# A change to a kernel

A Trainium2 kernel in raw Bass. Each change is traced through the code before it is run; then its result is given, and at the end why.

## The inputs

From the reference program:

~~~python
D_MODEL = 1024
BATCH = 1
SEQ = 256
DEPTH = 1
MEM_LEN = 256
POOL_WINDOWS = (2, 4, 8, 16)
POOL_GROUPS = 4
POOL_GROUP_DIM = D_MODEL // 8
POOL_DIM = POOL_GROUPS * POOL_GROUP_DIM
MLA_HEADS = 8
QK_NOPE_DIM = 128
QK_ROPE_DIM = 64
V_HEAD_DIM = 128
Q_LORA_RANK = 384
KV_LORA_RANK = 256
MLA_V_DIM = MLA_HEADS * V_HEAD_DIM
ROPE_THETA = 10000.0
Q_BLOCK = 128
XATTN_HEADS = 4
XATTN_HEAD_DIM = 128
XATTN_DIM = XATTN_HEADS * XATTN_HEAD_DIM
N_BRANCHES = 3
IN_SPLIT_SIZES = (POOL_DIM, Q_LORA_RANK, KV_LORA_RANK, QK_ROPE_DIM, XATTN_DIM, N_BRANCHES * D_MODEL)
D_IN = sum(IN_SPLIT_SIZES)
N_GROUPS = 4
EXPERTS_PER_GROUP = 8
N_EXPERTS = N_GROUPS * EXPERTS_PER_GROUP
TOP_K = 2
D_EXPERT = D_MODEL // 4
MOE_BLOCK = 128
RMS_EPS = 1e-6
NEG_INF = -1e30
N_HEADS = 16
HEAD_DIM = D_MODEL // N_HEADS
N_MIXERS = 2
CHUNK = 64
LEFT_CHUNKS = 8
BAND = (LEFT_CHUNKS + 1) * CHUNK
REL_CLIP = 128
N_REL = (CHUNK - 1) + REL_CLIP + 1
N_A_LAYERS = (DEPTH + N_MIXERS - 1) // N_MIXERS
def setup_inputs(seed=0):
    out = dict(first_inputs(seed))
    for name, value in second_inputs(seed + 1).items():
        if name != "x":
            out[name + "_2"] = value
    return out
def setup_inputs(seed=0):
    import zlib
    import numpy as np
    out = dict(_drawn_inputs(seed))
    spreads = {}
    factors = {'gate_b': 3.337,
     'mem_norm_g': 2.777,
     'b_router_group': 8.0,
     'b_router_expert': 2.71,
     'g_post_mix_2': 3.501,
     'g_pre_ffn_2': 3.595,
     'g_post_ffn_2': 4.84}
    for name, (base, spread) in spreads.items():
        noise = np.random.default_rng([zlib.crc32(name.encode()), seed]).standard_normal(out[name].shape)
        drawn = base * np.exp(spread * noise) if base else spread * noise
        out[name] = __import__('jax').numpy.asarray(drawn.astype(out[name].dtype))
    for name, factor in factors.items():
        out[name] = (out[name] * factor).astype(out[name].dtype)
    return out
~~~

## The kernel

This version passes the check below. Parts that the changes do not touch are left out, as marked.

~~~python
from contextlib import ExitStack
import numpy as np
import concourse.bass as bass
from concourse import mybir
F = mybir.dt.float32
FR = mybir.dt.float32r
I32 = mybir.dt.int32
ALU = mybir.AluOpType
ACT = mybir.ActivationFunctionType
AX = mybir.AxisListType.X
P = 128
RAW = 8
DENSE = 5
EXT = 10
BIG = 4
PIECES = 4
AHEAD = 3
FILL_X = 2
# ... lines 19 to 25 stand in the diff
CAP = 32
NEG = -1.0e30
EPS = 1e-6
MAGIC = 12582912.0
ABSENT = 3.0e38
TAKEN = 2.0e38
PI_IN = 3.1415925
TWO_PI_1 = 6.28125
TWO_PI_2 = float(np.float32(2 * np.pi - 6.28125))
TWO_PI_3 = float(2 * np.pi - 6.28125 - float(np.float32(2 * np.pi - 6.28125)))
G_MIX, G_MEM, G_Q, G_KV, G_POOL, G_MIX2, G_FFN2, G_ROUTE, G_FIN, G_EXP, G_END = np.cumsum([0, 8, 8, 3, 2, 4, 8, 8, 8, 8, 8]).tolist()
C_ID, C_G, C_TRI, C_ONE, C_MASK, C_IOTA, C_RANK, C_INVF, C_END = np.cumsum([0, 128, G_END, 128, 1, 256, 32, 4, 32]).tolist()
RMS = {n: 8 * i for i, n in enumerate(("mem", "x", "q", "kv", "h2", "fin", "pre", "o", "ffn", "out"))}
def shape_constants():
    c = np.zeros((P, C_END), np.float32)
    c[:, C_ID:C_ID + P] = np.eye(P)
    c[:, C_TRI:C_TRI + P] = np.triu(np.ones((P, P)), 1)
    c[:, C_ONE] = 1.0
    causal = np.where(np.tril(np.ones((P, P))) > 0, 0.0, NEG)
    c[:, C_MASK + P:C_MASK + 2 * P] = causal
    c[:, C_IOTA:C_IOTA + CAP] = np.arange(CAP)
    c[:, C_RANK:C_RANK + 4] = 4 - np.arange(4)
    c[:, C_INVF:C_INVF + 32] = (np.float32(1.0) / (np.float32(10000.0) ** (np.arange(0, 64, 2, dtype=np.float32) / np.float32(64)))).astype(np.float32)
    pool = np.zeros((4, 256, 256), np.float32)
    for g, w in enumerate((2, 4, 8, 16)):
        for s in range(256):
            n = min(s + 1, w)
            pool[g, s + 1 - n:s + 1, s] = np.float32(1.0) / np.float32(n)
            pool[g, s, s] -= 1.0
    pool = np.ascontiguousarray(pool.reshape(4, 2, P, 256).transpose(2, 1, 0, 3)).reshape(P, 2048)
    return c, pool
class Points:
    def __init__(self, semaphore):
        self.semaphore, self.sems, self.value, self.real = semaphore, {}, {}, False
        self.begin()
    def begin(self):
        self.count, self.latest = {}, None
    def up(self, name, *key):
        if name not in self.sems:
            self.sems[name] = self.semaphore("p_" + name.replace(" ", "_"))
        n = self.count[name] = self.count.get(name, 0) + 1
        assert self.real or (name, key) not in self.value, (name, key)
        self.value[name, key] = n
        self.latest = (self.sems[name], n)
        return self.sems[name], 1
    def at(self, name, *key):
        return (self.sems[name], self.value[name, key]) if self.real else (None, 1)
    def own(self):
        return self.latest
class Counting:
    engine = None
    def nothing(self, *args, **named):
        return self
    wait_ge = then_inc = matmul = transpose = copy = activation = tensor_copy = tensor_tensor = nothing
    tensor_scalar = scalar_tensor_tensor = tensor_reduce = tensor_tensor_reduce = reciprocal = memset = nothing
    max = match_replace = dma_start = value_load = nothing
class Piece:
    def __init__(self, unit, first, rows, k0, last):
        self.unit, self.first, self.rows, self.k0, self.last = unit, first, rows, k0, last
class Weights:
    def __init__(self):
        self.units, self.pieces, self.run, self.raws, self.key, self.total = [], [], {}, {}, {}, {}
        self.dense_end = self.expert_end = None
    def split(self, key, *srcs, k0=0, total=None):
        self.run.setdefault(key, [])
        self.total[key] = total or sum(s.shape[1] for s in srcs)
        for src in srcs:
            k, n = src.shape[1], int(np.prod(src.shape[2:]))
            per = max(1, 1024 // n)
            for a in range(0, k, per):
                rows = min(per, k - a)
                self.run[key].append(len(self.pieces))
                self.pieces.append(Piece(len(self.units), a, rows, k0, k0 + rows == self.total[key]))
                k0 += rows
            self.units.append((src, (k, n), True))
    def whole(self, key, src):
        self.raws[key], self.key[len(self.units)] = len(self.units), key
        self.units.append((src, tuple(src.shape[1:]), False))
    def plan(self):
        freed = [u for u in range(self.dense_end) if self.units[u][2]]
        self.slot, self.before, self.nth = [0] * self.dense_end, [None] * self.dense_end, []
        for n, u in enumerate(freed):
            self.slot[u] = n % DENSE
            self.before[u] = freed[n - DENSE] if n >= DENSE else None
        apart = [u for u in range(self.dense_end) if not self.units[u][2]]
        for n, u in enumerate(apart):
            self.slot[u] = DENSE + n
        left = [(self.slot[u], u) for u in freed[-DENSE:]]
        uses = [max(q for q in range(self.dense_pieces) if q % PIECES // 2 == z) for z in range(2)]
        self.half_first = uses.index(min(uses))
        self.half_use = min(uses)
        near, far = ([(RAW + z, None) for z in (h, 2 + h)] for h in (self.half_first, 1 - self.half_first))
        ring = ([(RAW - 1, None)] + [(self.slot[u], u) for u in apart] + [(RAW + EXT + z, None) for z in (1, 2, 3)]
                + [(RAW + z, None) for z in (8, 9)] + left[:1] + [(RAW + EXT + BIG, None)]
                + [(RAW + z, None) for z in (6, 7)] + left[1:] + near + [(RAW + z, None) for z in (4, 5)] + far
                + [(RAW + EXT, None), (RAW + EXT + BIG + 1, None)])
        order = [ring[n % len(ring)][0] for n in range(self.expert_end - self.dense_end)]
        held = dict(ring)
        for n, m in ((-14, -4), (-13, -3)):
            order[n], order[m] = order[m], order[n]
        for u, z in zip(range(self.dense_end, self.expert_end), order):
            self.slot.append(z)
            self.before.append(held[z])
            held[z] = u
        left = [u for u in range(self.expert_end - len(ring), self.expert_end) if self.slot[u] < RAW]
        for u in range(self.expert_end, len(self.units)):
            n = u - self.expert_end
            self.before.append(left[n] if n < RAW else u - RAW)
            self.slot.append(self.slot[self.before[u]])
# ... lines 135 to 140 stand in the diff
        self.final = {}
        for q, p in enumerate(self.pieces):
            self.final[p.unit] = q
    def laid(self):
        self.begin, parts, n = {}, [], 0
        for u, (src, _, _) in enumerate(self.units):
            if not self.dense_end <= u < self.expert_end:
                self.begin[u] = n
                parts.append(np.ascontiguousarray(src).reshape(-1))
                n += parts[-1].size
            elif u in self.halved:
                self.begin[u] = n
                parts.append(np.ascontiguousarray(src.reshape(P, 2, 1024).transpose(1, 0, 2)).reshape(-1))
                n += parts[-1].size
        return np.concatenate(parts)
def weights(a):
    wt = Weights()
    def tiles(w):
        return w.reshape(-1, P, w.shape[-1]).transpose(1, 0, 2)
    def rows4(w, c0, c1):
        v = tiles(w)[:, :, c0:c1]
        return [v[:, k:min(k + 4, v.shape[1])] for k in range(0, v.shape[1], 4)]
    w_in, w_mem_kv = a["w_in"], a["w_mem_kv"]
    first, *rest = rows4(w_mem_kv[0], 0, 512)
    wt.split(("mkv", 0), first[:, 0:2], first[:, 2:4], *(r[:, z:z + 2] for r in rest for z in (0, 2)))
    wt.split(("mkv", 1), *rows4(w_mem_kv[0], 512, 1024))
    wt.split("xq", *rows4(w_in[0], 1216, 1728))
    wt.split("qd", *rows4(w_in[0], 512, 896))
    wt.split("kvd", *rows4(w_in[0], 896, 1216))
    wt.split("pool", *rows4(w_in[0], 0, 512))
    uq = tiles(a["w_uq"][0]).reshape(P, -1, 8, 192)
    wt.split("uqr", uq[:, :, :, 128:192])
    wt.whole("poolc", a["cst_pool"].reshape(P, 8, -1))
    wt.whole("poolw", a["pool_w"][0].transpose(1, 0, 2))
    for z in range(2):
        wt.split(("uqn", z), uq[:, :, 4 * z:4 * z + 4, 0:128])
    for key in ("uk", "uv"):
        for z in range(2):
            wt.split((key, z), tiles(a[f"w_{key}"][0])[:, :, 512 * z:512 * z + 512])
    def gate(br, c):
        col = 1728 + 1024 * br + 512 * c
        wt.split(("gate", br, c), *rows4(w_in[0], col, col + 512))
    for br, w in ((0, a["w_br_pool"]), (2, a["w_br_mem"])):
        for c in range(2):
            gate(br, c)
            wt.split(("br", br, c), *rows4(w[0], 512 * c, 512 * c + 512))
    for c in range(2):
        gate(1, c)
    for c in range(2):
        wt.split(("br", 1, c), *rows4(a["w_br_mla"][0], 512 * c, 512 * c + 512))
    for k in (0, 4):
        for c in range(2):
            wt.split(("out", c), rows4(a["w_out"][0], 512 * c, 512 * c + 512)[k // 4], k0=k, total=8)
    wt.dense_end, wt.dense_pieces = len(wt.units), len(wt.pieces)
    for g in range(8):
        for key, w in (("eg", "w_gate_e"), ("eu", "w_up_e"), ("ed", "w_down_e")):
            for n in range(4 * g, 4 * g + 4):
                wt.whole((key, n), a[w][0, n].reshape(P, -1, a[w].shape[-1]))
    wt.expert_end = len(wt.units)
    for c in range(4):
        for n, key in enumerate("qkv"):
            col = 1024 * n + 256 * c
            w = tiles(a["w_qkv_2"][0])[:, :, col:col + 256]
            wt.split((key, c), *((w[:, 0:4], w[:, 4:8]) if (key, c) == ("q", 0) else (w,)))
    for k in range(0, 8, 2):
        wt.split(("o", k // 2), tiles(a["w_o_2"][0])[:, k:k + 2, :])
    for c in range(12):
        if c < 11:
            for key, w in (("fg", "w_gate_2"), ("fu", "w_up_2")):
                wt.split((key, c), tiles(a[w][0])[:, :, 256 * c:256 * c + 256])
        if c:
            wt.split(("fd", c - 1), tiles(a["w_down_2"][0, 256 * c - 256:256 * c, :]))
    wt.plan()
    return wt
def whole(steps):
    for _ in steps:
        pass
def beside(main, fill, n):
    for _ in main:
        for _ in range(n):
            next(fill, None)
def build(nc, wt, x, mem, positions, gate_b, w_gate_e, w_up_e, w_down_e, grow, w_route, b_route, rel_ext, cst, dense,
          out, force_general=False):
    with ExitStack() as ctx:
        program(nc, ctx, x, mem, positions, gate_b, grow, w_route, b_route, rel_ext, cst, out, wt, dense, w_gate_e, w_up_e,
                w_down_e, force_general)
def program(nc, ctx, x, mem, positions, gate_b, grow, w_route, b_route, rel_ext, cst, out, wt, dense,
            w_gate_e, w_up_e, w_down_e, force_general):
    def sb(name, shape, dt=F):
        return ctx.enter_context(nc.sbuf_tensor(name, shape, dt))
    def sem(name):
        return ctx.enter_context(nc.semaphore(name))
    points = Points(sem)
# ... lines 234 to 253 left out
    C = sb("C", [P, C_END])
# ... lines 255 to 273 left out
        return k[:, 0:4], k[:, 4:8]
    def mx(h):
        return st[:, 80 + 2 * (h % 4):82 + 2 * (h % 4)]
    def sums(h):
        c = 4 * (h % 4)
        return rt[:, c:c + 2], rt[:, c + 2:c + 4]
    xkT = big[:, 0:1024].rearrange("p (t n) -> p t n", t=4)
    xv = big[:, 1024:2048].rearrange("p (t n) -> p t n", t=2)
    xqT = big[:, 2048:3072].rearrange("p (t n) -> p t n", t=4)
    krT = [big[:, 4352 + 256 * a:4608 + 256 * a] for a in range(2)]
    qrT = big[:, 4864:5888].rearrange("p (t n) -> p t n", t=4)
    qnT = big[:, 5888:7936].rearrange("p (t n) -> p t n", t=8)
    knT = big[:, 7936:9984].rearrange("p (t n) -> p t n", t=8)
    vv = H
    lat = big[:, 5888:6656].rearrange("p (i n) -> p i n", i=2)
    kr = big[:, 6656:6912].rearrange("p (i n) -> p i n", i=2)
    lat2 = big[:, 6912:7424].rearrange("p (i n) -> p i n", i=2)
    square_ = big[:, 7424:7936]
    fr = [big[:, a:a + 64].rearrange("p (i c) -> p i c", i=2) for a in (8000, 8064, 8128)]
    L3 = [big[:, 8448 + 512 * z:8960 + 512 * z] for z in range(3)]
    merged = big[:, 0:2048].rearrange("p (i n) -> p i n", i=2)
    uu = big[:, 2048:3072].rearrange("p (i n) -> p i n", i=2)
    pT = gb[:, 0, :].rearrange("p (g n) -> p g n", g=4)
    gbt = [gb[:, 0, 0:512], gb[:, 0, 512:1024]]
    gts = [[gb[:, 1, 0:512], gb[:, 1, 512:1024]], [S[0], S[1]]]
    wr = junk[:, 512:800].rearrange("p (k n) -> p k n", k=8)
    brow = rt[:, 16:52]
    x1T = big[:, 512:2560].rearrange("p (t n) -> p t n", t=8)
    h2T = big[:, 5888:7936].rearrange("p (t n) -> p t n", t=8)
    XE = big[:, 0:1024].rearrange("p (t n) -> p t n", t=8)
    CM = big[:, 1024:1280]
    hot, weighed = big[:, 1280:1536], big[:, 1536:1792]
    last_weighed = big[:, 1280:1792]
    YE = [junk[:, 512 * c:512 * c + 512] for c in range(2)]
    MO = big[:, 3840:5888].rearrange("p (i n) -> p i n", i=2)
    MOT = ext[:, 9, :]
    AE = [S[0][:, 0:256], S[1][:, 0:256]]
    AT = [S[0][:, 256:512], S[1][:, 256:512]]
    YE7 = [junk[:, 256 * j:256 * j + 256] for j in range(4)]
    CM7 = [ext[:, 8, 256 * j:256 * j + 256] for j in range(4)]
    bias = big[:, 0:4096].rearrange("p (h n) -> p h n", h=16)
    qT = big[:, 4096:6144].rearrange("p (t n) -> p t n", t=8)
    kT = big[:, 6144:8192].rearrange("p (t n) -> p t n", t=8)
    ah = [frb[:, 512 * z:512 * z + 512].rearrange("p (k n) -> p k n", k=2) for z in range(2)]
    al = [frb[:, 1024 + 512 * z:1536 + 512 * z].rearrange("p (k n) -> p k n", k=2) for z in range(2)]
    R = rt[:, 64:584]
    def pair(a, n):
        return R[:, a:a + 2 * n].rearrange("p (i n) -> p i n", i=2)
    L, EM, M, W, PX, E32 = pair(0, 36), pair(72, 32), pair(136, 32), pair(200, 32), pair(264, 32), pair(328, 32)
    E4, OG, top, TT = pair(392, 4), pair(400, 4), pair(408, 8), pair(440, 32)
    g1, ng, gs, nm, tm_, sm = (pair(504 + 2 * n, 1) for n in range(6))
    gl, el = L[:, :, 0:4], L[:, :, 4:36]
    kept_W = E32
    tri, ones = C[:, C_TRI:C_TRI + P], C[:, C_ONE:C_ONE + 1].to_broadcast([P, P])
    AG = junk[:, 0:512].rearrange("p (k n) -> p k n", k=2)
    WC = S[0][:, 0:64].rearrange("p (i n) -> p i n", i=2)
    WD = S[0][:, 64:128].rearrange("p (i n) -> p i n", i=2)
    wg_, wu_, wd_ = raw[:, 5, :], raw[:, 6, :], raw[:, 7, :]
    wide_slots = [big[:, 1792 + 2048 * z:3840 + 2048 * z] for z in range(BIG)]
    def slot_view(u):
        z, (k, n) = wt.slot[u], wt.units[u][1]
        if z < RAW:
            v = raw[:, z, 0:k * n]
        elif z < RAW + EXT:
            v = ext[:, z - RAW, 0:k * n]
        else:
            v = (wide_slots + [t.rearrange("p a n -> p (a n)") for t in (gb, X)])[z - RAW - EXT][:, 0:k * n]
        return v.rearrange("p (k n) -> p k n", k=k)
    def halves(q):
        p = wt.pieces[q]
        n = wt.units[p.unit][1][1]
        return [t[:, q % PIECES, 0:p.rows * n].rearrange("p (k n) -> p k n", k=p.rows) for t in (wh, wl)]
    def piece_view(q):
        p = wt.pieces[q]
        return slot_view(p.unit)[:, p.first:p.first + p.rows, :]
    s_slot = [sem(f"s_slot{z}") for z in range(RAW + EXT + BIG + 2)]
    def landed(u):
        return s_slot[wt.slot[u]], wt.nth[u]
    def released(u):
        if wt.units[u][2]:
# ... lines 354 to 359 stand in the diff
        return s_load[name], 16 * n
    last = {key: run[-1] for key, run in wt.run.items()}
    LATE = wt.dense_pieces
    branches = [(br, c) for br in (0, 2, 1) for c in range(2)]
    f_go, f_w, f_t, f_h, f_g, f_s, f_a, f_y, f_end, f_done, f_m, f_back = (
        sem(n) for n in ("f_go", "f_w", "f_t", "f_h", "f_g", "f_s", "f_a", "f_y", "f_end", "f_done", "f_m", "f_back"))
    limit = -1 if force_general else CAP
    rr = rms("pre")[1][:, 2:4]
    krow = rt[:, 64:320]
    diag = rt[:, 320:576]
    under_split = {wt.key[u][0:1] + (wt.key[u][1] // 4,): u
                   for u in range(wt.expert_end) for z in range(4)
                   if wt.slot[u] == RAW + z and RAW + z not in wt.slot[u + 1:wt.expert_end]}
    def rows_at(place):
        b, half_ = place
        return bank[b][:, 256 * half_:256 * half_ + 256]
    def turned(k):
        return bank[4 + k // 2][:, 256 * (k % 2):256 * (k % 2) + 256]
    def copied(b):
        return "MOT act" if b < 6 else "MOT dve"
    def causal_parts(s):
        return s[:, 0:128], s[:, 128:384]
    def pooled(g):
        return at("taken", "poolc") if g == 3 else at("pooled", g)
    def mixed_at(h):
        return at("taken", "poolw") if h == 3 else at("mixed", h)
    def sync(e, real):
        def fetch(u):
            if wt.before[u] is not None:
                e.wait_ge(*released(wt.before[u]))
            k, n = wt.units[u][1][0], int(np.prod(wt.units[u][1][1:]))
            if u in wt.begin:
                src = dense[wt.begin[u]:wt.begin[u] + P * k * n].rearrange("(p m) -> p m", p=P)
            else:
                key, n_ = wt.key[u]
                src = {"eg": w_gate_e, "eu": w_up_e, "ed": w_down_e}[key][0, n_].rearrange("(p k) n -> p (k n)", p=P)
            e.dma_start(slot_view(u).rearrange("p k n -> p (k n)"), src).then_inc(s_slot[wt.slot[u]], 16)
        def fetch_halved():
            for a in range(2):
                for u in wt.halved:
                    e.wait_ge(*(released(wt.before[u]) if a else at("half taken")))
# ... lines 401 to 406 stand in the diff
            br, c = branches[n]
            if n == 0:
                e.wait_ge(*mixed_at(3))
            elif n > 1:
                e.wait_ge(*at("biased", n - 2, 1))
            if n == 4:
                e.wait_ge(*at("values", "m", 7))
                load("wr", wr, w_route.rearrange("p (k n) -> p k n", k=8))
            load(f"gate{n % 2}", gbt[n % 2], gate_b[0, br:br + 1, 512 * c:512 * c + 512].to_broadcast([P, 512]))
        xs, ov = (v.rearrange("a (i p) n -> p (a i) n", p=P) for v in (x, out))
        load("mem0", memory[:, 0], mem[0])
        load("ident", C[:, 0:C_TRI], cst[:, 0:C_TRI])
        for c in range(4):
            fetch(c)
            if c < 3:
                load(f"mem{c + 1}", memory[:, c + 1], mem[c + 1])
        fetch(4)
        load("x", X[:, :, :], xs)
        load("cst", C[:, C_TRI:C_END], cst[:, C_TRI:C_END])
        load("pos", posi[:, :], positions)
        load("br", brow, b_route.to_broadcast([P, 36]))
        def first_unit(*key):
            return wt.pieces[wt.run[key][0]].unit
        def expert(n):
            if n == 3:
                e.wait_ge(*at("values", "m", 7))
            if n == 6:
                e.wait_ge(*at("piece", last["br", 2, 1]))
            if n == 9:
                e.wait_ge(*at("merged", 4, 1))
                e.wait_ge(*at("biased", 5, 1))
            if n == 10:
                e.wait_ge(*at("piece", last["br", 1, 1]))
            if n == 16:
                e.wait_ge(*at("piece", wt.half_use))
            if n == 18:
                e.wait_ge(*at("piece", last["out", 1]))
            if n == 22:
                e.wait_ge(*at("logits", 1))
            if n == 23:
                e.wait_ge(*at("h2", 1))
# ... lines 448 to 454 stand in the diff
            (("br", 1, 1), 1)))}
        expert_at = {first_unit(*key) + k: n for n, (key, k) in enumerate((
            (("uv", 0), 0), (("gate", 2, 0), 0), (("gate", 2, 0), 1), (("gate", 1, 1), 1), (("br", 1, 0), 0),
            (("br", 1, 0), 1), (("br", 1, 1), 1), (("out", 0), 0), (("out", 1), 2)))}
        for u in range(DENSE, wt.dense_end):
            if u in bias_at:
                gate_bias(bias_at[u])
            fetch(u)
            if u in expert_at:
                expert(expert_at[u])
        for n in range(9, wt.expert_end - wt.dense_end):
            expert(n)
        e.wait_ge(*at("counted"))
        flag_value = e.value_load(flag[0:1, 0:1], min_val=0, max_val=256)
        if real:
            with e.If(flag_value > limit):
                general_sync(e)
        for n in range(RAW):
            if n == 5:
                e.wait_ge(*released(max(u for u in range(wt.expert_end) if wt.slot[u] == RAW + EXT + BIG)))
                load("gfin", gb[:, 1, :], grow[0:1, :].to_broadcast([P, 1024]))
                load("pm", gb[:, 0, :], grow[1:2, :].to_broadcast([P, 1024]))
            fetch(wt.expert_end + n)
        e.wait_ge(*at("block 1", 1, 1))
        load("pf", gb[:, 1, :], grow[2:3, :].to_broadcast([P, 1024]))
        load("bias", bias, rel_ext)
        for u in range(wt.expert_end + RAW, len(wt.units)):
            fetch(u)
        for i in range(2):
            for c in range(2):
                cols = slice(512 * c, 512 * c + 512)
                e.wait_ge(*at("added", "out", i, c))
                load("out", ov[:, i, cols], X[:, i, cols])
        e.wait_ge(s_load["out"], 64)
    def general_sync(e):
        e.wait_ge(*at("combined", 6))
        with e.Fori(0, 32) as n:
            e.wait_ge(f_go, 1)
            e.sem_clear(f_go)
            e.dma_start(wg_, w_gate_e[0, bass.ds(n, 1)].rearrange("e (p k) n -> p (e k n)", p=P)).then_inc(f_w, 16)
            e.dma_start(wu_, w_up_e[0, bass.ds(n, 1)].rearrange("e (p k) n -> p (e k n)", p=P)).then_inc(f_w, 16)
            e.dma_start(wd_.rearrange("p (k n) -> p k n", k=2),
                        w_down_e[0, bass.ds(n, 1)].rearrange("e (k p) n -> p (e k) n", p=P)).then_inc(f_w, 16)
        e.wait_ge(f_go, 1)
    def tensor(e, real):
        tenant = {}
        def enter(b, *freed):
            if tenant.get(b):
                e.wait_ge(*at(*tenant[b]))
            tenant[b] = freed
        def warm(n, b, src=None):
            src = C if src is None else src
            enter(b)
            for _ in range(n):
                e.matmul(bank[b][:, 0:P], src[:, 0:P], src[:, 0:P], start=True, stop=True)
        def turn(name, src, nt, banks, ready, freed="lo", only=None):
            n = 0
            for a in range(0, nt, 4) if only is None else only:
                for i in range(2):
                    k = min(4, nt - a)
                    b = banks[n]
                    n += 1
                    enter(b, freed, name, a, i)
                    for point in ready[i]:
                        e.wait_ge(*point)
                    for j in range(k):
                        t = e.transpose(bank[b][:, P * j:P * j + P], src[:, i, P * (a + j):P * (a + j) + P], ident)
                    t.then_inc(*up("turn", name, a, i))
        def turn_tiles(name, src, table, tiles, ready):
            for k in tiles:
                enter(table[k][0], "lo", name, k)
            for i in range(2):
                e.wait_ge(*ready[i])
                for k in tiles:
                    t = e.transpose(rows_at(table[k])[:, P * i:P * i + P], src[:, i, P * k:P * k + P], ident)
            t.then_inc(*up("turn", name, tiles[0]))
        def spread(name, b):
            enter(b, name, 0)
            e.wait_ge(*at("diag", name))
            for i in range(2):
# ... lines 535 to 540 left out
        def tokens(key, d, y, freed, ready=(), later=()):
            yh, yl = y
            cols = wt.units[wt.pieces[wt.run[key][0]].unit][1][1]
            for q in wt.run[key]:
# ... lines 545 to 551 left out
                order = [(kk, i) for kk in range(p.rows) for i in range(2)]
                for kk, i in sorted(order, key=lambda s: s[1]) if p.last else order:
                    if (p.k0 + kk, i) == (0, 1):
                        enter(2 * d + 1, *freed, 1)
                    k, sl = p.k0 + kk, slice(P * i, P * i + P)
                    t = two_term(bank[2 * d + i][:, 0:cols], ((yh[:, k, sl], h[:, kk]), (yl[:, k, sl], h[:, kk]),
                                                              (yh[:, k, sl], l[:, kk])), k == 0, k == wt.total[key] - 1)
                    if p.last and (kk, i) == (p.rows - 1, 0):
# ... lines 560 to 562 left out
        def features(key, b0, y, freed, ready=(), later=(), row=None):
            yh, yl = y
            m = wt.units[wt.pieces[wt.run[key][0]].unit][1][1] // P
            for q in wt.run[key]:
# ... lines 567 to 571 left out
                for kk in range(p.rows):
                    if row:
                        e.wait_ge(*at(*row, p.k0 + kk))
                    for j in range(m):
                        k, sl = p.k0 + kk, slice(P * j, P * j + P)
                        if k == 0 and j % 2 == 0:
                            enter(b0 + j // 2, *freed, j // 2)
                        t = two_term(bank[b0 + j // 2][:, 256 * (j % 2):256 * (j % 2) + 256],
                                     ((h[:, kk, sl], yh[:, k]), (h[:, kk, sl], yl[:, k]), (l[:, kk, sl], yh[:, k])),
# ... lines 581 to 583 left out
        def joint(key, banks, freed, row=None, aside=None):
            for q in wt.run[key]:
# ... lines 586 to 588 left out
                for kk in range(p.rows):
                    k = p.k0 + kk
# ... lines 591 to 595 left out
                    for j, b in enumerate(banks):
                        if k == 0:
                            enter(b, *freed, j)
                        e.matmul(bank[b][:, :], h[:, kk, cols[j]], hT_both[:, k], start=(k == 0), stop=(k == 7),
                                 skip_group_check=True)
                    for j, b in enumerate(banks):
                        t = e.matmul(bank[b][:, 0:256], l[:, kk, cols[j]], hT[0][:, k], start=False, stop=(k == 7),
# ... lines 603 to 627 left out
        def memory_keys(c):
# ... lines 629 to 631 left out
            for n, (w, y) in enumerate(((h, mT[0]), (h, mT[1]), (l, mT[0]))):
                if n == 2:
                    e.wait_ge(*at("wl", q))
                for kk in range(2):
                    k = 2 * c + kk
                    if n < 2:
                        e.wait_ge(*at(("hi", "lo")[n], "mem", k))
                    for j in range(4):
                        if n == k == j % 2 == 0:
                            enter(j // 2, "kept xk", j // 2)
                        t = e.matmul(bank[j // 2][:, 256 * (j % 2):256 * (j % 2) + 256], w[:, kk, P * j:P * j + P], y[:, k],
# ... lines 643 to 647 left out
        warm(WARM[0], 4, gb[:, 0, :])
        e.wait_ge(*have("ident"))
        turn_memory(0)
        warm(WARM[1], 0)
# ... lines 652 to 717 left out
        def pooling():
            yield from tokens("pool", 1, hT, ("kept", "u"))
            for g in range(5):
                if g < 4:
                    enter(4 + g % 2, "kept", "pT", g)
                    if g == 0:
                        e.wait_ge(*landed(wt.raws["poolc"]))
                    w = slot_view(wt.raws["poolc"])
# ... lines 726 to 731 left out
                if g:
# ... lines 733 to 736 left out
                    if h == 0:
                        e.wait_ge(*landed(wt.raws["poolw"]))
                    e.matmul(bank[6 + h % 2][:, 0:256], slot_view(wt.raws["poolw"])[:, h, :],
# ... lines 740 to 768 left out
        causal = (0, 128, 256)
        mid = middle()
        mixed_ = mixed()
        next(mixed_)
        beside(attention("x", 4, x_scores, (0, 256, 128, 384), x_values), mixed_, FILL_X)
        whole(mixed_)
        next(mid)
        beside(attention("m", 8, m_scores, causal, m_values), mid, FILL_M)
        whole(mid)
        whole(gate(4))
        whole(gate(5))
        whole(branch(4, mT, at("finished", "m", 7)))
        tail = branch(5, mT, at("finished", "m", 7), 1)
        for _ in range(2):
            next(tail)
        turn("merged", merged, 8, (4, 5), [[at("merged", 4, 1)], []], only=(0,))
        whole(tail)
        out = [tokens(("out", c), c, mo, ("x1", c), [at("lo", "merged", 0, 1)], [at("lo", "merged", 4, 1)]) for c in range(2)]
        for _ in range(2):
            next(out[0])
        turn("merged", merged, 8, (6, 7), [[at("merged", 5, 1)], []], only=(4,))
        for _ in range(2):
            next(out[1])
        whole(out[0])
        def logits(a, i):
            if a == 0:
                enter(i, "L", i)
                if i == 0:
                    e.wait_ge(*at("route gains"))
            for k in range(a, a + 4):
                if k % 2 == 0:
                    e.wait_ge(*at("x1T act" if k == 6 else "x1T", k))
                t = e.matmul(bank[i][:, 0:36], x1T[:, k, P * i:P * i + P], wr[:, k, :], start=(k == 0), stop=(k == 7))
            if a:
                t.then_inc(*up("logits", i))
        def turn_x1(a, i):
            for k in range(a, a + 4):
                if i == 0 and k % 2 == 0:
                    enter(4 + k // 2, copied(4 + k // 2), 4 + k // 2)
                if k == a:
                    e.wait_ge(*at("x1", a // 4, i))
                t = e.matmul(turned(k)[:, P * i:P * i + P], X[:, i, P * k:P * k + P], ident, start=(i == 0 and k % 2 == 0),
                             stop=False, is_transpose=True, skip_group_check=True)
            t.then_inc(*up("turn", "x1", a, i))
        next(out[1])
        for i in range(2):
            turn_x1(0, i)
        whole(out[1])
        for i in range(2):
            turn_x1(4, i)
            logits(0, i)
        for i in range(2):
            logits(4, i)
        warm(WARM[4], 3)
        enter(2, "ranked")
        e.wait_ge(*at("M"))
        e.matmul(bank[2][:, 0:32], tri, M[:, 0, :], start=True, stop=True)
        e.matmul(bank[2][:, 32:64], ones, M[:, 0, :], start=True, stop=False)
        e.matmul(bank[2][:, 32:64], tri, M[:, 1, :], start=False, stop=True).then_inc(*up("rank"))
        enter(0, "counted")
        e.matmul(bank[0][:, 64:96], ones, M[:, 0, :], start=True, stop=False)
        e.matmul(bank[0][:, 64:96], ones, M[:, 1, :], start=False, stop=True).then_inc(*up("count"))
        warm(WARM[5], 3)
        def gather(g):
            e.wait_ge(*at("sel", g))
            if g == 0:
                e.wait_ge(*at("h2", 1))
            for a in range(2):
                enter(2 + a, ("XE dve", "XE act")[a], g)
                for kk in range(4 * a, 4 * a + 4):
                    for i in range(2):
                        t = e.matmul(bank[2 + a][:, P * (kk % 4):P * (kk % 4) + P], H[:, i, P * kk:P * kk + P],
                                     hot[:, P * i:P * i + P], start=(i == 0), stop=(i == 1))
                t.then_inc(*up("gathered", g, a))
        def gather_weights(g):
            enter(1, "CM", g)
            e.wait_ge(*at("sel weights", g))
            for i in range(2):
                t = e.transpose(bank[1][:, P * i:P * i + P], weighed[:, P * i:P * i + P], ident)
            t.then_inc(*up("CM turned", g))
# ... lines 849 to 859 stand in the diff
                        t = e.matmul(bank[0][32 * j:32 * j + 32, 256 * half_:256 * half_ + 256],
                                     XE[:, kk, 32 * j:32 * j + 32], slot_view(wt.raws[key, 4 * g + j])[:, kk, :],
                                     start=(kk == 0), stop=(kk == 7))
                    if g == half_ == 0 and kk == 3:
                        t.then_inc(*up("half taken"))
                t.then_inc(*up("taken", key, g))
        def turn_hidden(g):
            z = g % 2
            enter(1, "AT", g)
            e.wait_ge(*at("expert a", g))
            for k in range(2):
                t = e.transpose(bank[1][:, P * k:P * k + P], AE[z].rearrange("p (c k) -> p k c", k=2)[:, k, :], ident)
            t.then_inc(*up("AT turned", g))
        def experts_down(g):
            z = g % 2
            turn_hidden(g)
            for n in range(4):
                e.wait_ge(*landed(wt.raws["ed", 4 * g + n]))
            e.wait_ge(*at("AT", g))
            for c in range(2):
                enter(2 + c, ("YE act", "YE dve")[c], g)
                for k in range(2):
                    for j in range(4):
                        t = e.matmul(bank[2 + c][32 * j:32 * j + 32, :], AT[z][:, P * k + 32 * j:P * k + 32 * j + 32],
                                     slot_view(wt.raws["ed", 4 * g + j])[:, k, 512 * c:512 * c + 512],
                                     start=(k == 0), stop=(k == 1))
                t.then_inc(*(up("taken", "ed", g) if c else up("down", g)))
        def combine(g):
            for k in range(8):
                if k % 4 == 0:
                    e.wait_ge(*at(("YE act", "YE dve")[k // 4], g))
                t = e.matmul(turned(k), YE[k // 4][:, P * (k % 4):P * (k % 4) + P], CM, start=False, stop=False,
                             skip_group_check=True)
            t.then_inc(*up("combined", g))
        def gather_last_weights():
            for r in range(2):
                enter(1, "CM", 7, r)
                e.wait_ge(*at("sel weights", 7, r))
                for n in range(4):
                    t = e.transpose(bank[1][:, P * n:P * n + P], last_weighed[:, P * n:P * n + P], ident)
                t.then_inc(*up("CM turned", 7, r))
        def last_down(j):
            b, ed = 2 + j % 2, wt.raws["ed", 28 + j]
            e.wait_ge(*landed(ed))
            enter(b, "YE act", 7, j)
            for k in range(2):
                for r in range(4):
                    t = e.matmul(bank[b][32 * r:32 * r + 32, 0:256], AT[1][:, P * k + 32 * j:P * k + 32 * j + 32],
                                 slot_view(ed)[:, k, 256 * r:256 * r + 256], start=(k == 0), stop=(k == 1))
            t.then_inc(*(up("taken", "ed", 7) if j == 3 else up("down", 7, j)))
        def last_combine(j):
            e.wait_ge(*at("YE act", 7, j))
            for s in range(2):
                for r in range(4):
                    k, rows = 2 * r + s, slice(32 * r, 32 * r + 32)
                    t = e.matmul(turned(k), YE7[j][rows, P * s:P * s + P], CM7[j][rows, :], start=False, stop=(j == 3),
                                 skip_group_check=True)
                    if j == 3 and s:
                        t.then_inc(*up("combined", 7, k))
        gather(0)
        for g in range(8):
            if g == 4:
                e.wait_ge(*at("counted"))
                flag_value = e.value_load(flag[0:1, 0:1], min_val=0, max_val=256)
            experts(g)
            if g < 7:
                gather_weights(g)
                gather(g + 1)
                experts_down(g)
                combine(g)
            if g == 6:
                gather_last_weights()
                if real:
                    with e.If(flag_value > limit):
                        general_tensor(e)
        turn_hidden(7)
        e.wait_ge(*at("AT", 7))
        for j in range(4):
            last_down(j)
            if j:
                last_combine(j - 1)
        last_combine(3)
        warm(WARM[2], 0)
# ... lines 943 to 997 left out
        def wide(q, freed, y, first, final, ready, parts=((0, 0), (0, 1), (1, 0), (1, 1))):
# ... lines 999 to 1001 left out
            for i, c in parts:
# ... lines 1003 to 1009 left out
                elif final:
# ... lines 1011 to 1030 left out
        warm(WARM[3], 4)
# ... lines 1032 to 1095 left out
    def scalar(e, real):
        split, limit_q = [0], [LATE]
        def split_to(n):
            while split[0] <= min(n, limit_q[0] - 1):
                q = split[0]
                p = wt.pieces[q]
                if p.first == 0:
                    e.wait_ge(*landed(p.unit))
                if q == LATE:
                    for u in under_split.values():
                        e.wait_ge(*released(u))
# ... lines 1107 to 1334 left out
        for g in range(8):
# ... lines 1336 to 1339 left out
            e.wait_ge(*at("taken", "eu", g))
# ... lines 1341 to 1470 left out
    def vector(e, real):
# ... lines 1472 to 1580 left out
        def latents():
# ... lines 1582 to 1592 left out
            for i in range(2):
                src, tm = bank[i], L3[2][:, 128 * i:128 * i + 128]
                e.tensor_scalar(lat2[:, i, :], src[:, 0:256], rms("kv")[1][:, i:i + 1], None, ALU.mult)
                x1, x2, ct, sn = src[:, 256:288], src[:, 288:320], cosb[:, i, :], sinb[:, i, :]
# ... lines 1597 to 2128 left out
def kernel(**inputs):
# ... lines 2130 to 2145 left out
    wt = weights(a)
    arrays = {
        "x": a["x"], "mem": np.ascontiguousarray(a["mem"].reshape(2, P, 4, 256).transpose(2, 1, 0, 3)).reshape(4, P, 512),
        "positions": np.ascontiguousarray(a["positions"].reshape(2, P).T), "gate_b": a["gate_b"],
        "w_gate_e": a["w_gate_e"], "w_up_e": a["w_up_e"], "w_down_e": a["w_down_e"],
# ... lines 2151 to 2162 left out
~~~

## The check

Each version is built for the chip and then run in the instruction-level simulator with its race detector on. The run must end, and the outputs must be finite and agree with the reference within bounds. A version can fail by a data race, a semaphore race, a deadlock, NaN or inf, wrong values, a read of memory that it has not written, or a refusal by the build. The simulator fills memory that was never written with NaN and refuses most reads of bytes that still belong to an earlier tile.

## Change 1, to the kernel above

~~~diff
--- before.py
+++ after.py
@@ -19,7 +19,7 @@
 FILL_M = 2
 FILL_B = (1, 2, 1, 2) * 3
 TILE_AT = {12: 0, 13: 1, 14: 2, 15: 3, 16: 4, 17: 5, 18: 6}
-WARM = (7, 6, 6, 9, 10, 4, 13)
+WARM = (7, 6, 6, 9, 10, 4, 6)
 MEM_AT = ((4, 0), (5, 0), (6, 0), (7, 0), (2, 0), (3, 0), (4, 1), (5, 1))
 X_AT = ((4, 0), (5, 0), (6, 0), (7, 0), (4, 1), (5, 1), (6, 1), (7, 1))
 FFN_AT = ((0, 0), (1, 0), (2, 0), (3, 0), (6, 0), (7, 0), (0, 1), (1, 1))
@@ -135,6 +135,7 @@
         times = {}
         self.halved = [u for u in range(self.dense_end, self.expert_end)
                        if self.key.get(self.before[u]) in [("eg", n) for n in range(4)]]
+        self.last_up = [self.raws["eu", n] for n in range(28, 32)]
         for u, z in enumerate(self.slot):
             times[z] = times.get(z, 0) + (32 if u in self.halved else 16)
             self.nth.append(times[z])
@@ -354,6 +355,7 @@
             return at("wl", wt.final[u])
         key = wt.key[u]
         return at("taken", key[0], key[1] // 4) if key[0] in ("eg", "eu", "ed") else at("taken", key)
+    s_second = sem("s_second")
     s_load = {n: sem("s_" + n) for n in ("ident", "mem0", "mem1", "mem2", "mem3", "cst", "x", "pos", "gate0", "gate1",
                                          "gfin", "wr", "br", "pm", "pf", "bias", "out")}
     def have(name, n=1):
@@ -401,6 +403,14 @@
                     first = wt.begin[u] + 1024 * P * a
                     e.dma_start(slot_view(u).rearrange("p k n -> p (k n)")[:, 1024 * a:1024 * a + 1024],
                                 dense[first:first + 1024 * P].rearrange("(p m) -> p m", p=P)).then_inc(s_slot[wt.slot[u]], 16)
+        def fetch_last_up():
+            for a in range(2):
+                for u in wt.last_up:
+                    if a == 0:
+                        e.wait_ge(*released(wt.before[u]))
+                    src = w_up_e[0, wt.key[u][1]].rearrange("(p k) n -> p (k n)", p=P)
+                    e.dma_start(slot_view(u).rearrange("p k n -> p (k n)")[:, 1024 * a:1024 * a + 1024],
+                                src[:, 1024 * a:1024 * a + 1024]).then_inc(s_slot[wt.slot[u]] if a == 0 else s_second, 16)
         def load(name, dst, src):
             e.dma_start(dst, src).then_inc(s_load[name], 16)
         def gate_bias(n):
@@ -448,7 +458,9 @@
             u = wt.dense_end + n
             if u == wt.halved[0]:
                 fetch_halved()
-            elif u not in wt.halved:
+            elif u == wt.last_up[0]:
+                fetch_last_up()
+            elif u not in wt.halved + wt.last_up:
                 fetch(u)
         bias_at = {first_unit(*key) + k: n for n, (key, k) in enumerate((
             (("gate", 2, 0), 0), (("gate", 2, 1), 0), (("gate", 1, 0), 0), (("gate", 1, 1), 1), (("br", 1, 0), 1),
@@ -849,11 +861,13 @@
         def experts(g):
             enter(0, "expert a", g)
             for half_, key in enumerate(("eg", "eu")):
-                if half_ and g == 7:
-                    warm(WARM[6], 3)
+                parted = half_ and g == 7
                 for n in range(4):
                     e.wait_ge(*landed(wt.raws[key, 4 * g + n]))
                 for kk in range(8):
+                    if parted and kk == 4:
+                        warm(WARM[6], 3)
+                        e.wait_ge(s_second, 64)
                     if half_ == 0 and kk % 4 == 0:
                         e.wait_ge(*at(("XE dve", "XE act")[kk // 4], g))
                     for j in range(4):
~~~

### Trace

**Step 1. The hunks in order.**
- `WARM[6]` goes from 13 to 6. It is the number of filler matmuls into bank 3.
- `plan` gains `self.last_up`, the units of ("eu", 28) to ("eu", 31). `nth` is computed as before.
- A semaphore `s_second` is allocated.
- `fetch_last_up` issues eight DMAs. The first four cover columns 0:1024 and increment `s_slot[...]`. The other four cover columns 1024:2048 and increment `s_second`.
- `expert` calls it at the first of the four units and skips the other three.
- `experts(7)` moves the warm from before the "eu" waits to kk == 4, followed by `e.wait_ge(s_second, 64)`.

**Step 2. Which units and slots.** Each group adds 12 expert units: eg 0-3, eu 4-7, ed 8-11. Group 7 starts at 84, so eu 28..31 are relative units 88..91, which are consecutive. The ring has 1+2+3+2+1+1+2+4+2+2+2+2 = 24 entries. 88 % 24 = 16, so they take entries 16..19: the two `near` slots (RAW+h and RAW+2+h) and slots 12 and 13. The swaps exchange relative 82 with 92 and 83 with 93, and touch none of the four. With distinct slots, no two of the eight DMAs overlap, the halves of one slot being disjoint columns.

**Step 3. Is any unit fetched twice or never?** `halved` holds units whose `before` is eg 0..3 (relative 0..3), hence relative 24..27. It is disjoint from 88..91. In `for n in range(9, ...)`, n = 88 reaches `elif u == wt.last_up[0]`. For n = 89, 90 and 91, `u not in wt.halved + wt.last_up` is false, so nothing is issued. n = 92 goes to `fetch`. Each unit is fetched exactly once, and no `if n ==` gate lies in 88..91.

**Step 4. Do the halves match what is read?** `w_up_e[0, 28]` is [1024, 256]. The rearrange with p = 128 gives [128, 2048], with k = 8 runs of 256. Columns 0:1024 are kk 0..3 and 1024:2048 are kk 4..7. `slot_view(...)[:, kk, :]` reads columns 256·kk onward: kk = 3 ends at 1024 and kk = 4 begins there. The boundary agrees with `kk == 4`. The source is the same tensor and order that `fetch` uses for keys outside `wt.begin`; expert units that are not halved are absent from `begin`. Each DMA has 128 partitions with 4096-byte contiguous rows and stays inside the slot.

**Step 5. Semaphore values on the slots.** `nth` counts 16 for a unit outside `halved`. A last_up unit increments its slot semaphore by 16 once, with a = 0; with a = 1 the increment goes to `s_second`. So `landed(u)` is met exactly when the first half has landed. Could a later increment on these slots fill it early? Units after `expert_end` use `left`, restricted to `self.slot[u] < RAW`, while the four slots are at or above RAW. No later increment exists there. Earlier increments were consumed before `released(before)` could be true.

**Step 6. The value of `s_second`.** Four DMAs add 16 each, for a total of 64, and the wait is for 64. The Trainium skill's DMA page warns that an intermediate sum does not identify which DMA landed. Here the wait asks for the full total, with no other incrementer or clear, so only all four complete transfers can meet it. kk 0..3 of all four experts do not need it. It is used once, outside any loop on the device.

**Step 7. Overwriting the old tenants.** `before` for relative 88..91 is 64..67, which are eu of group 5, so `released` is "taken","eu",5. Does the second half lack that wait? The a = 0 pass places all four waits on the sync queue before any a = 1 issue, and the sequencer does not pass a blocked wait. Issue of the second halves therefore follows the release of all four old tenants. Closed by `if a == 0: e.wait_ge(*released(wt.before[u]))`.

**Step 8. Who overwrites these slots afterwards?** The danger is a writer that counts on the landing of only the first half. `under_split` records the last occupants of RAW..RAW+3: two are eu units of group 7, the other two ed of group 6 after the swap. `split_to` waits for `released`, meaning "taken","eu",7, before late pieces. That increment sits on the last kk = 7 matmul, and the PE passed `s_second >= 64` before issuing kk = 4. PE matmuls complete in program order, so the release covers both halves. Writers into slots 12 and 13 after the experts, if any, are in left-out lines; anything ordered on the group's release is ordered in the same way. General-path staging uses raw slots 5, 6 and 7, none of the four.

**Step 9. Can it deadlock?** The second halves follow the first halves immediately with no new wait between them. The `released` waits in front of them are for taken eu 5, which precedes experts(7) on PE. Unit 92 comes behind them with its old wait. The PE wait on `s_second` depends only on DMAs already issuable. No cycle forms.

**Step 10. The moved warm.** `warm(6, 3)` calls `enter(3)`. The tenant of bank 3 is ("YE dve", 6) from `experts_down(6)`, already awaited in `combine(6)`, so the vector reader is finished. The warm matmuls run with start=True while four accumulations are open in bank 0. Does start there clear bank 0's bits? The Trainium skill's PSUM page limits the clearing to the bank written, across the quadrants written. Bank 3 is separate, so kk = 4..7 still add to kk = 0..3. The operand is `C`, loaded long before. `last_down(1)` later starts bank 3 anew on the same engine. The tenant is `()` after the warm in both positions. Dropping seven matmuls removes only filler, since nothing reads them.

**Step 11. Within bank 0.** The eu groups of the four j lie in four different quadrants, each with its own start at kk = 0. The pause at kk = 4 leaves them open but adds no writer. "taken" for eg is incremented before the eu loop as before. The scalar lines before its wait on ("taken", "eu", g) are left out. With kk 4..7 delayed, a read of the gate half would gain no new relation to PE, because no old wait was removed.

**Step 12. The dry pass and names.** `parted` is 0 or a boolean. `Counting` supports `wait_ge`, `dma_start` and `then_inc`. `s_second` is defined in `program`, outside `sync` and `tensor`, so both closures see it. No `up` point is added or moved to another engine. `raws["eu", n]` exists when `plan` runs. One more semaphore is taken; the printed sets total 24 + 12 + 17 plus the unprinted point names, so the sum cannot be formed.

**Step 13. Weighing.** No fault stands. The riskiest new access is the kk = 4..7 read of the eu 28..31 slots, which `landed` no longer covers. It is closed by `e.wait_ge(s_second, 64)` against exactly four increments of 16. Remaining doubt rests on the semaphore budget and left-out users of the slots. The forecast is that the version passes.

Verdict before the run: it passes the check (chance of passing: 92 in 100).

### Result

The version passed the check. It also gave the right result on a Trainium2 chip.

## Why change 1 passed

A near version failed with a semaphore race:

~~~text
SemaphoreRace: PE (I-3328) waits for semaphore $109 s_slot9 >= 64, which can be met by SP (I-338) (incremented it to 64) and also by SP (I-345) (incremented it to 80): on hardware the wait may pass after either.
~~~

From that version to this one:

~~~diff
--- before.py
+++ after.py
@@ -138,5 +138,5 @@
         self.last_up = [self.raws["eu", n] for n in range(28, 32)]
         for u, z in enumerate(self.slot):
-            times[z] = times.get(z, 0) + (32 if u in self.halved + self.last_up else 16)
+            times[z] = times.get(z, 0) + (32 if u in self.halved else 16)
             self.nth.append(times[z])
         self.final = {}
@@ -356,6 +356,5 @@
         key = wt.key[u]
         return at("taken", key[0], key[1] // 4) if key[0] in ("eg", "eu", "ed") else at("taken", key)
-    def half_landed(u):
-        return s_slot[wt.slot[u]], wt.nth[u] - 16
+    s_second = sem("s_second")
     s_load = {n: sem("s_" + n) for n in ("ident", "mem0", "mem1", "mem2", "mem3", "cst", "x", "pos", "gate0", "gate1",
                                          "gfin", "wr", "br", "pm", "pf", "bias", "out")}
@@ -412,5 +411,5 @@
                     src = w_up_e[0, wt.key[u][1]].rearrange("(p k) n -> p (k n)", p=P)
                     e.dma_start(slot_view(u).rearrange("p k n -> p (k n)")[:, 1024 * a:1024 * a + 1024],
-                                src[:, 1024 * a:1024 * a + 1024]).then_inc(s_slot[wt.slot[u]], 16)
+                                src[:, 1024 * a:1024 * a + 1024]).then_inc(s_slot[wt.slot[u]] if a == 0 else s_second, 16)
         def load(name, dst, src):
             e.dma_start(dst, src).then_inc(s_load[name], 16)
@@ -865,10 +864,9 @@
                 parted = half_ and g == 7
                 for n in range(4):
-                    e.wait_ge(*(half_landed if parted else landed)(wt.raws[key, 4 * g + n]))
+                    e.wait_ge(*landed(wt.raws[key, 4 * g + n]))
                 for kk in range(8):
                     if parted and kk == 4:
                         warm(WARM[6], 3)
-                        for n in range(4):
-                            e.wait_ge(*landed(wt.raws[key, 4 * g + n]))
+                        e.wait_ge(s_second, 64)
                     if half_ == 0 and kk % 4 == 0:
                         e.wait_ge(*at(("XE dve", "XE act")[kk // 4], g))
~~~

The easiest place to break was counting two halves of one slot. `fetch_last_up` issues both halves of each of the four units with no wait on the first half's completion, so both can be in flight.

In the near version both incremented `s_slot[wt.slot[u]]`, and `half_landed` waited for `wt.nth[u] - 16`. For slot 9, three earlier units bring the count to 48 by the printed ring, the first half to 64 and the second to 80. The message says exactly this: PE's wait for `s_slot9 >= 64` "can be met by SP (I-338)", which reached 64, "and also by SP (I-345)", which reached 80. The checker's rule is that an increment which a wait does not count must be ordered after the wait or after the increments that it counts; the second half's increment was ordered after neither. The DMA page gives the chip reason: a transfer's engines finish separately, so a later transfer's increments can fill an earlier one's count.

This version sends the second halves to `s_second` through `s_slot[wt.slot[u]] if a == 0 else s_second`. The slot semaphore then ends at the first half, which `landed` awaits. `e.wait_ge(s_second, 64)` asks for the whole of four increments of 16, so no partial mixture passes it, and it stands before kk == 4, where column 1024 begins. The old tenants are released before any second half is issued, because all four `released` waits lie in the a = 0 pass on the same queue.

The trace in hindsight. The forecast was right. Steps 5 and 6 decided it: one 16 per slot semaphore, and the full total of 64 on `s_second`. Recounts hold: a ring of 24, entries 16 to 19, old tenants relative 64 to 67, seven fewer matmuls, and 24 + 12 + 17 semaphores. The build and run settle the semaphore budget doubted in step 12, and show no conflict from left-out users of the slots in step 8 or from the unseen scalar lines in step 11; those two closed partly on left-out code. The chip result was reported separately and was right there too.

To carry over. When a load is split so that its first half is awaited alone, check that the second half, in flight with it, increments another semaphore, and that a semaphore shared by several transfers in flight together is awaited only at their full total.
